# A change to a kernel

A Trainium2 kernel in raw Bass. Each change is traced through the code before it is run; then its result is given, and at the end why.

## The inputs

From the reference program:

~~~python
D_MODEL = 1024
BATCH = 1
SEQ = 256
DEPTH = 2
N_HEADS = 8
HEAD_DIM = 64
ATTN_WIDTH = N_HEADS * HEAD_DIM
CONV_WIDTH = 512
CONV_K = 31
DILATED_GROUPS = ((128, 1), (512, 4), (2048, 16))
BLK = 128
ROPE_THETA = 10000.0
N_EXPERT_GROUPS = 4
EXPERTS_PER_GROUP = 8
N_EXPERTS = N_EXPERT_GROUPS * EXPERTS_PER_GROUP
EXPERT_FF = 512
TOP_K_IN_GROUP = 2
MOE_BLOCK = 128
PLE_DIM = 256
EPS = 1e-6
NEG_INF = -1e30
W_IN_SPLITS = (ATTN_WIDTH, 2 * ATTN_WIDTH, 3 * ATTN_WIDTH,
               3 * ATTN_WIDTH + CONV_WIDTH, 3 * ATTN_WIDTH + 2 * CONV_WIDTH,
               3 * ATTN_WIDTH + 2 * CONV_WIDTH + D_MODEL)
W_IN_COLS = 3 * ATTN_WIDTH + 2 * CONV_WIDTH + 2 * D_MODEL
DEPTH_2 = 1
D_RNN = 1344
LRU_BLOCKS = 4
LRU_BLOCK_W = D_RNN // LRU_BLOCKS
CONV_W = 4
LRU_C = 8.0
N_HEADS_2 = 16
N_KV_GROUPS = 4
HEADS_PER_GROUP = N_HEADS_2 // N_KV_GROUPS
CMP_BLOCK = 32
CMP_STRIDE = 16
SEL_BLOCK = 64
N_SELECT = 16
WINDOW = 512
PHI_HIDDEN = 256
Q_BLOCK = 32
SEL_FORCED = 1e4
def setup_inputs(seed=0):
    out = dict(first_inputs(seed))
    for name, value in second_inputs(seed + 1).items():
        if name != "x":
            out[name + "_2"] = value
    return out
def setup_inputs(seed=0):
    import zlib
    import numpy as np
    out = dict(_drawn_inputs(seed))
    spreads = {}
    factors = {'b_route_group': 2.852,
     'gate_a_b_2': 8.0,
     'gate_x_b_2': 4.384,
     'phi_k_pe_2': 8.0,
     'phi_v_pe_2': 3.797,
     'q_norm_2': 8.0,
     'kc_norm_2': 8.0,
     'ks_norm_2': 8.0,
     'kw_norm_2': 8.0}
    for name, (base, spread) in spreads.items():
        noise = np.random.default_rng([zlib.crc32(name.encode()), seed]).standard_normal(out[name].shape)
        drawn = base * np.exp(spread * noise) if base else spread * noise
        out[name] = __import__('jax').numpy.asarray(drawn.astype(out[name].dtype))
    for name, factor in factors.items():
        out[name] = (out[name] * factor).astype(out[name].dtype)
    return out
~~~

## The kernel

This version passes the check below. Parts that the changes do not touch are left out, as marked.

~~~python
from contextlib import ExitStack
import concourse.bass as bass
import numpy as np
from concourse import mybir
F32 = mybir.dt.float32
U32 = mybir.dt.uint32
ALU = mybir.AluOpType
ACT = mybir.ActivationFunctionType
AX_X = mybir.AxisListType.X
P = 128
T = 256
TT = T // P
D = 1024
DC = D // P
BANK = 512
BANKS = 8
EPS = 1e-6
NEG = -1e30
DEPTH = 2
HEADS, HD = 8, 64
AW = HEADS * HD
AC = AW // P
CW = 512
CC = CW // P
TAPS = 31
# ... lines 26 to 32 stand in the diff
DILATED = ((128, 1), (512, 4), (2048, 16))
RNN, RP = 1344, 112
RC = RNN // RP
RBLOCKS = 4
# ... lines 37 to 42 left out
NCMP = (T - CMP) // STRIDE + 1
# ... lines 44 to 55 left out
C_ID, C_MASK, C_COS, C_SIN, C_HEAD, C_IOTA, C_SEEN = 0, 128, 512, 768, 1024, 1152, 1160
C_SLOT = C_SEEN + TT * NCMP
C_UPTO = C_SLOT + SLOTS
C_ONE = C_UPTO + P
C_COLS = C_ONE + P
# ... lines 61 to 94 left out
        self.eng, self.sem, self.n = eng, sem, 0
# ... lines 96 to 105 left out
def first_block_layer(nc, ctx, dram, const, keep, layer):
    R = 6
    def sb(name, shape, dt=F32):
        return ctx.enter_context(nc.sbuf_tensor("l_" + name, shape, dt))
    sems = []
    def sem(name):
        sems.append(ctx.enter_context(nc.semaphore("l_" + name)))
        return sems[-1]
    xT, hT, sq, eps, ones = keep["xT"], keep["hT"], keep["sq"], keep["eps"], keep["ones"]
    ps = keep["ps"]
    ident = const[:, C_ID:C_ID + P]
    ring = sb("ring", [P, R, 4096])
# ... lines 118 to 137 left out
    S = sb("S", [P, 2, 3 * P])
    E = sb("E", [P, 2, 3 * P])
    PT = sb("PT", [P, 2, 3 * P])
# ... lines 141 to 146 left out
    gate = sb("gate", [P, TT, EXPERTS + 2])
    place = sb("place", [P, TT, EXPERTS + 2])
    gate_over = sb("gate_over", [P, TT, EXPERTS])
    most = sb("most", [1, 1], U32)
    silu = sb("silu", [P, FC, T])
    hid = qk[:, 0]
    htok = gates_ab[:, 0].rearrange("p (t c) n -> p t (c n)", t=TT)
# ... lines 154 to 166 stand in the diff
        col[n] = at
        at += dram[n].shape[-1] // P
    n_rows = at
    TAP0 = 48
    def param(name, c):
        return par[:, col[name] + c:col[name] + c + 1]
    def tap(c, k):
# ... lines 174 to 184 stand in the diff
            if stage in ("score", "probT", "o"):
                banks[stage, i] = {"score": i % 3, "probT": 3 + i % 3, "o": 6 + i % 2}[stage]
            else:
                banks[stage, i] = n % BANKS
                n += 1
    def bank(stage, i=0):
        return ps[banks[stage, i]]
    exp_bank = ps.__getitem__
    filled = {s: sem("filled_" + s) for s in stages}
    emptied = {s: sem("emptied_" + s) for s in stages}
    landed = [sem(f"landed{i}") for i in range(R)]
    params_in = sem("params_in")
    dve_steps, act_steps = sem("dve_steps"), sem("act_steps")
    squares = {n: sem("squares_" + n) for n in ("mix", "ffn", "ple")}
    normed = {n: sem("normed_" + n) for n in ("mix", "ffn", "ple")}
    centred, conv_act, rope_raw = sem("centred"), sem("conv_act"), sem("rope_raw")
    conv_out = sem("conv_out")
# ... lines 202 to 209 stand in the diff
        return lambda: dram[name][lay, :, c0:c0 + n].rearrange("a (c p) n -> p (a c) n", p=P)
    def w_all(name):
        return lambda: dram[name][lay].rearrange("a (c p) n -> p (a c) n", p=P)
    cu0, cg0 = 3 * AW, 3 * AW + CW
    ga0, gb0 = cg0 + CW, cg0 + CW + D
    stream = [
        (w_cols("w_in", cu0), "cu", 2), (w_cols("w_in", cg0), "cg", 2),
        (w_cols("w_in", 0), "q", 2), (w_cols("w_in", AW), "k", 2), (w_cols("w_in", 2 * AW), "v", 2),
        (w_cols("w_in", ga0), "ga", 2), (w_cols("w_in", ga0 + BANK), "ga", 4),
        (w_cols("w_in", gb0), "gb", 2), (w_cols("w_in", gb0 + BANK), "gb", 4),
        (w_all("w_attn_out"), "y_a", 4), (w_all("w_conv_out"), "y_b", 4),
# ... lines 221 to 238 stand in the diff
        return slice(2 * b, 2 * b + 2)
    def flat(x):
        return x.rearrange("p c n -> p (c n)")
    def squares_and_root(act, name):
        for h in range(2):
            nc.scalar.activation(sq[:, 4 * h:4 * h + 4, :], xT[:, 4 * h:4 * h + 4, :], ACT.Square).then_inc(squares[name], 1)
# ... lines 245 to 263 left out
    def mean(pe, claim, name, src, chunks_, sem_ready, stage, step=4):
# ... lines 265 to 270 left out
    def project(claim, i, stage, n0, src, kc, cols=4):
# ... lines 272 to 277 left out
                                          src[:, k, :], start=(k == 0), stop=(k == kc - 1))
            mm.then_inc(filled[stage], 1)
    def over_block():
# ... lines 281 to 300 stand in the diff
                    for f in range(FC):
                        pe.wait_ge(emptied["gate_up"], e * 4 + (f + 1))
                        for half in range(2):
                            for k in range(DC):
                                mm = nc.tensor.matmul(ps[f][:, half * T:(half + 1) * T], slot(over_slots[half])[:, k, f * P:(f + 1) * P],
                                                      hT[:, k, :], start=(k == 0), stop=(k == DC - 1))
                        mm.then_inc(filled["gate_up"], 1)
                    pe.wait_ge(landed[2], (e + 1) * 16)
                    pe.wait_ge(emptied["gate_up"], e * 4 + 8)
                    for t in range(TT):
                        for half in range(2):
                            n = 2 * t + half
                            pe.wait_ge(emptied["down"], e * 4 + (n + 1))
# ... lines 314 to 317 left out
                            mm.then_inc(filled["down"], 1)
                pe.wait_ge(emptied["down"], EXPERTS * 4 + 4)
                for b in range(4):
                    for m in range(2):
                        for t in range(TT):
                            c = 2 * b + m
                            mm = nc.tensor.transpose(bank("turn", b)[:, m * T + t * P:m * T + (t + 1) * P],
                                                     yacc[:, t, c * P:(c + 1) * P], ident)
                    mm.then_inc(filled["turn"], 1)
            @block.gpsimd
            def _(pool):
                nc.gpsimd.memset(yacc, 0.0).then_inc(zeroed, 1)
            @block.scalar
# ... lines 331 to 337 stand in the diff
                vec = nc.vector
                dve.wait_ge(zeroed, 1)
                with dve.Fori(0, EXPERTS) as e:
                    for f in range(FC):
                        dve.wait_ge(silu_ready, e * 4 + (f + 1))
                        vec.tensor_tensor(hid[:, f, :], ps[f][:, T:2 * T], silu[:, f], ALU.mult).then_inc(emptied["gate_up"], 1)
                    dve.wait_ge(emptied["down"], e * 4 + 4)
# ... lines 345 to 351 stand in the diff
                for b in range(4):
                    dve.wait_ge(filled["turn"], b + 1)
                    x = flat(xT[:, chunks(b), :])
                    vec.tensor_tensor(x, x, bank("turn", b)[:], ALU.add)
    def ple_block():
        with nc.Block(no_gpsimd_drain=True) as block:
            @block.tensor
            def _(pe):
                claim, _ = claimer(pe)
# ... lines 361 to 380 left out
            def _(act):
                for h in range(2):
                    nc.scalar.activation(sq[:, 4 * h:4 * h + 4, :], xT[:, 4 * h:4 * h + 4, :], ACT.Square).then_inc(squares["ple"], 1)
                act.wait_ge(filled["pT"], 1)
                nc.scalar.copy(pT[:].rearrange("p c n -> p (c n)"), bank("pT")[:]).then_inc(emptied["pT"], 1)
# ... lines 386 to 392 left out
            def _(dve):
                step = Chain(dve, dve_steps)
                vec = nc.vector
                for b in range(4):
                    dve.wait_ge(filled["ple"], b + 1)
                    vec.tensor_copy(flat(gates_ab[:, 0, chunks(b), :]), bank("ple", b)[:]).then_inc(emptied["ple"], 1)
# ... lines 399 to 407 left out
    with nc.Block(no_gpsimd_drain=True) as block:
        @block.sync
        def _(sp):
            at = 0
            for n in names:
                k = dram[n].shape[-1] // P
                sp.dma_start(rows[at:at + k, :], dram[n][lay].rearrange("a (c p) -> (a c) p", p=P)).then_inc(params_in, 16)
                at += k
            sp.dma_start(taprows[:], dram["w_dw"][lay].rearrange("a k c -> (a k) c")).then_inc(params_in, 16)
            sp.dma_start(wroute[:, :, 0:GROUPS], dram["w_route_group"][lay].rearrange("a (c p) n -> p (a c) n", p=P)).then_inc(params_in, 16)
            sp.dma_start(wroute[:, :, GROUPS:], dram["w_route_expert"][lay].rearrange("a (c p) n -> p (a c) n", p=P)).then_inc(params_in, 16)
            sp.dma_start(broute[:, 0:GROUPS], dram["b_route_group"][lay]).then_inc(params_in, 16)
            sp.dma_start(broute[:, GROUPS:], dram["b_route_expert"][lay]).then_inc(params_in, 16)
            sp.dma_start(ptok[:], dram["p"][lay, 0].rearrange("a (t p) n -> p (a t) n", p=P)).then_inc(params_in, 16)
            for i, (src, _, _) in enumerate(stream):
                if i >= R:
                    _, stage, n = stream[i - R]
# ... lines 425 to 442 stand in the diff
                sp.wait_ge(landed[(N1 + j) % R], 16 * ((N1 + j) // R + 1))
        @block.tensor
        def _(pe):
            claim, last_in = claimer(pe)
            def weights(i):
                pe.wait_ge(landed[i % R], 16 * (i // R + 1))
# ... lines 449 to 478 left out
            def prob_t(h):
# ... lines 480 to 484 left out
                nc.tensor.transpose(out[:, T:3 * P], e[:, T:3 * P], ident).then_inc(filled["probT"], 1)
# ... lines 486 to 524 left out
            for b in range(4):
                out = claim("htok", b)
                t, half = b // 2, b % 2
                for c in range(4):
                    mm = nc.tensor.transpose(out[:, c * P:(c + 1) * P], hT[:, 4 * half + c, t * P:(t + 1) * P], ident)
                mm.then_inc(filled["htok"], 1)
            out = claim("place", 0)
            pe.wait_ge(mask_ready, 1)
            upto, one = const[:, C_UPTO:C_UPTO + P], const[:, C_ONE:C_ONE + P]
            nc.tensor.matmul(out[:, 0:EXPERTS], upto, gate_over[:, 0, :], start=True, stop=True)
            nc.tensor.matmul(out[:, EXPERTS:2 * EXPERTS], one, gate_over[:, 0, :], start=True, stop=False)
            nc.tensor.matmul(out[:, EXPERTS:2 * EXPERTS], upto, gate_over[:, 1, :], start=False, stop=True)
            nc.tensor.matmul(out[0:1, 2 * EXPERTS:3 * EXPERTS], one[:, 0:1], gate_over[:, 0, :], start=True, stop=False)
            nc.tensor.matmul(out[0:1, 2 * EXPERTS:3 * EXPERTS], one[:, 0:1], gate_over[:, 1, :], start=False, stop=True)\
                .then_inc(filled["place"], 1)
# ... lines 540 to 602 stand in the diff
            squares_and_root(act, "mix")
            for b in range(2):
                act.wait_ge(filled["cg"], b + 1)
                nc.scalar.activation(sig[:, b], bank("cg", b)[:], ACT.Sigmoid).then_inc(emptied["cg"], 1)
            for n, stage in enumerate(("q", "k")):
                for b in range(2):
# ... lines 609 to 615 left out
                    nc.scalar.copy(raw[:, b], src[:]).then_inc(rope_raw, 1)
            for t in range(TT):
                act.wait_ge(filled["v"], t + 1)
                nc.scalar.copy(v[:, t], bank("v", t)[:]).then_inc(emptied["v"], 1)
# ... lines 620 to 624 left out
            for h in range(HEADS + 1):
# ... lines 626 to 634 left out
                if h >= 1:
# ... lines 636 to 639 left out
                    nc.scalar.copy(PT[:, g % 2], bank("probT", g)[:, 0:3 * P]).then_inc(emptied["probT"], 1)
                    if g % 2 and g >= 3:
                        c = g // 2 - 1
                        act.wait_ge(filled["o"], 2 * c + 2)
                        nc.scalar.copy(attn[:, c, :], bank("o", c)[:, 0:T]).then_inc(emptied["o"], 1)
            act.wait_ge(filled["o"], HEADS)
            nc.scalar.copy(attn[:, AC - 1, :], bank("o", AC - 1)[:, 0:T]).then_inc(emptied["o"], 1)
# ... lines 647 to 652 left out
            act.wait_ge(emptied["w_out"], 4)
            squares_and_root(act, "ffn")
            for b in range(4):
                act.wait_ge(filled["htok"], b + 1)
                nc.scalar.copy(htok[:, b // 2, b % 2 * BANK:(b % 2 + 1) * BANK], bank("htok", b)[:]).then_inc(emptied["htok"], 1)
            act.wait_ge(lmax_ready, 1)
            for t in range(TT):
                nc.scalar.activation(rt[:, t, 4:8], logit[:, t, 0:GROUPS], ACT.Exp, bias=rt[:, t, 0:1],
# ... lines 661 to 684 stand in the diff
            vec = nc.vector
            step(vec.memset(u[:, :, 0:TAPS - 1], 0.0))
            step(vec.memset(one_row[:], 1.0))
            step(vec.memset(gate[:, :, EXPERTS:], 0.0))
            step(vec.memset(place[:, :, EXPERTS:], 0.0))
# ... lines 690 to 701 left out
            def taps(cs):
                for k in range(TAPS):
                    for c in cs:
# ... lines 705 to 709 left out
                        else:
                            vec.scalar_tensor_tensor(conv[:, c, :], x, tap(c, k), conv[:, c, :], ALU.mult, ALU.add).then_inc(conv_out, 1)
                    if k < TAPS - 1:
                        step.settle()
            def rope(n, stage):
                for b in range(2):
# ... lines 716 to 721 left out
                    vec.tensor_tensor(qk[:, n, chunks(b), :], a, r, ALU.add).then_inc(emptied[stage], 1)
# ... lines 723 to 726 left out
            for h in range(HEADS + 1):
                if h < HEADS:
# ... lines 729 to 732 left out
                    vec.scalar_tensor_tensor(s, bank("score", h)[:, 0:3 * P], HD ** -0.5, const[:, C_MASK:C_MASK + 3 * P],
                                             ALU.mult, ALU.add).then_inc(emptied["score"], 1)
# ... lines 735 to 783 left out
            dve.wait_ge(emptied["w_out"], 4)
            normalise(dve, step, "ffn")
            dve.wait_ge(filled["route"], 1)
            vec.tensor_copy(flat(logit[:]), bank("route")[:, 0:TT * ROUTES]).then_inc(emptied["route"], 1)
# ... lines 788 to 826 left out
            each(lambda t: vec.tensor_scalar(rt[:, t, 40:48], iota, rt[:, t, 28:29], rt[:, t, 30:31], ALU.is_equal, ALU.mult))
            each(lambda t: vec.tensor_scalar(rt[:, t, 48:56], iota, rt[:, t, 29:30], rt[:, t, 31:32], ALU.is_equal, ALU.mult))
            step(vec.tensor_tensor(rt[:, :, 40:48], rt[:, :, 40:48], rt[:, :, 48:56], ALU.add))
            step.settle()
            for g in range(GROUPS):
# ... lines 832 to 838 stand in the diff
            dve.wait_ge(mask_ready, 1)
            dve.wait_ge(filled["place"], 1)
            upto = bank("place")[:, 0:TT * EXPERTS].rearrange("p (t e) -> p t e", t=TT)
            step(vec.tensor_tensor(placed, upto, gate_over[:], ALU.mult))
            step(vec.tensor_reduce(top[0:1, 0, 0, 0:1], bank("place")[0:1, 2 * EXPERTS:3 * EXPERTS], AX_X, ALU.max))
            step.settle()
# ... lines 845 to 875 stand in the diff
        over_block()
    nc.end_ifs()
    clear(nc, sems)
# ... lines 879 to 881 left out
def second_block(nc, ctx, dram, const, keep, bias_rows, out):
    R = 3
    def sb(name, shape, dt=F32):
        return ctx.enter_context(nc.sbuf_tensor("b_" + name, shape, dt))
    sems = []
    def sem(name):
        sems.append(ctx.enter_context(nc.semaphore("b_" + name)))
        return sems[-1]
    xT, hT, sq, eps, ones, ps = (keep[k] for k in ("xT", "hT", "sq", "eps", "ones", "ps"))
    ident = const[:, C_ID:C_ID + P]
    ring = sb("ring", [P, R, 4096])
# ... lines 893 to 912 left out
    S, E, PT = soft[:, 0], soft[:, 1], soft[:, 2]
# ... lines 914 to 940 left out
    def hidden(c, n=1):
        reg = (region_x, region_c, region_g)[c // 12]
        return reg[:, c % 12 * T:(c % 12 + n) * T]
# ... lines 944 to 951 left out
    col, at = {}, 0
# ... lines 953 to 957 left out
    rcol, at = {}, 0
# ... lines 959 to 971 left out
    for stage, count in stages.items():
# ... lines 973 to 978 left out
    def bank(stage, i=0):
        return ps[banks[stage, i]]
    filled = {s: sem("filled_" + s) for s in stages}
    emptied = {s: sem("emptied_" + s) for s in stages}
    landed = [sem(f"landed{i}") for i in range(R)]
# ... lines 984 to 993 left out
    stream = []
# ... lines 995 to 998 left out
    for name, stage in (("gate_a_w_2", "lru_r"), ("gate_x_w_2", "lru_i")):
# ... lines 1000 to 1010 left out
    for name, stage in (("phi_k_w1_2", "hid_k"), ("phi_v_w1_2", "hid_v")):
        stream.append((dram[name][0].rearrange("(c p) n -> p c n", p=P), stage, 1))
    for name, stage in (("proj_b_2", "y_b"), ("w_out_2", "w_out")):
# ... lines 1014 to 1019 left out
    S_OF, at = {}, 0
    for i, (_, stage, _) in enumerate(stream):
        S_OF.setdefault(stage, i)
    mlp_slots = sem("mlp_slots")
    def slot(i):
        p, c, n = stream[i][0].shape
        return ring[0:p, i % R, 0:c * n].rearrange(three, c=c)
    with nc.Block(no_gpsimd_drain=True) as block:
        @block.sync
        def _(sp):
# ... lines 1030 to 1053 left out
            for i, (src, stage, n) in enumerate(stream):
# ... lines 1055 to 1057 left out
                if i >= R:
                    _, before, m = stream[i - R]
# ... lines 1060 to 1070 left out
            for b in range(4):
                sp.wait_ge(emptied["mlp_out"], b + 1)
                t, half = b // 2, b % 2
# ... lines 1074 to 1077 left out
        def _(pe):
# ... lines 1079 to 1086 left out
            def weights(i):
                pe.wait_ge(landed[i % R], 16 * (i // R + 1))
                return slot(i)
# ... lines 1090 to 1094 left out
                    mm = nc.tensor.matmul(out[:, 0:T], ones["D"][:], sq[:, c, :], start=(c == 0), stop=(c == DC - 1))
# ... lines 1096 to 1287 left out
            for s in range(8):
                w = weights(S_OF["mlp_out"] + s)
                pe.wait_ge(squared, 2 * s + 2)
                for k in range(4):
                    for b in range(4):
                        t, half = b // 2, b % 2
# ... lines 1294 to 1296 left out
            for b in range(4):
                t, half = b // 2, b % 2
# ... lines 1299 to 1303 left out
        def _(act):
# ... lines 1305 to 1346 left out
            flat = lambda x: x.rearrange("p c n -> p (c n)")
# ... lines 1348 to 1430 left out
        def _(dve):
            step = Chain(dve, dve_steps)
            vec = nc.vector
            flat = lambda x: x.rearrange("p c n -> p (c n)")
# ... lines 1435 to 1516 left out
                vec.scalar_tensor_tensor(dst, dst, param(name.removesuffix("_") + "_norm_2"), rstd[:, 0:k],
                                         ALU.mult, ALU.mult).then_inc(normed[name], 1)
# ... lines 1519 to 1575 left out
            for i in range(N + 1):
                if i < N:
# ... lines 1578 to 1581 left out
                    vec.scalar_tensor_tensor(s, bank("score", i)[:, 0:3 * P], HD ** -0.5, bias3[:, i // 2, :],
                                             ALU.mult, ALU.add).then_inc(emptied["score"], 1)
# ... lines 1584 to 1587 left out
                if i >= 1:
# ... lines 1589 to 1595 left out
                    vec.tensor_scalar(E[:, g, P:], E[:, g, P:], ssum[:, g, 1:2], None, ALU.mult).then_inc(probs_ready, 1)
            for b in range(4):
# ... lines 1598 to 1603 left out
                vec.tensor_tensor(y, y, x, ALU.add).then_inc(emptied["y_b"], 1)
            for b in range(4):
                dve.wait_ge(filled["w_out"], b + 1)
                x = flat(xT[:, 2 * b:2 * b + 2, :])
                vec.tensor_tensor(x, x, bank("w_out", b)[:], ALU.add).then_inc(emptied["w_out"], 1)
            dve.wait_ge(emptied["w_out"], 4)
            normalise("mlp", "norm_mlp_2", hT)
            for b in range(16):
                dve.wait_ge(emptied["mlp_in"], b + 1)
                x = stat[:, b % 2]
# ... lines 1614 to 1621 stand in the diff
    "proj_a", "proj_b", "w_out", "norm_mlp", "w_mlp_in", "w_mlp_out")]
def build(nc, dram, table, far, near, out):
    with ExitStack() as ctx:
        def sb(name, shape, dt=F32):
            return ctx.enter_context(nc.sbuf_tensor(name, shape, dt))
        keep = dict(xT=sb("xT", [P, DC, T]), hT=sb("hT", [P, DC, T]), sq=sb("sq", [P, DC, T]), eps=sb("eps", [P, 1]),
                    ones=dict(D=sb("ones_d", [P, P]), C=sb("ones_c", [P, P])))
        keep["ps"] = [ctx.enter_context(nc.psum_tensor(f"ps{i}", [P, BANK], F32)) for i in range(BANKS)]
        const = sb("const", [P, C_COLS])
        ps, xT = keep["ps"], keep["xT"]
        with ExitStack() as pro:
            xtok = pro.enter_context(nc.sbuf_tensor("xtok", [P, TT, D], F32))
            loaded, turned, copied = (pro.enter_context(nc.semaphore(n)) for n in ("loaded", "turned", "copied"))
            with nc.Block(no_gpsimd_drain=True) as block:
                @block.sync
                def _(sp):
                    sp.dma_start(xtok[:], dram["x"][0].rearrange("(t p) n -> p t n", p=P)).then_inc(loaded, 16)
                    sp.dma_start(const[:], table).then_inc(loaded, 16)
                @block.tensor
                def _(pe):
# ... lines 1642 to 1650 left out
                def _(dve):
# ... lines 1652 to 1654 left out
                    for b in range(4):
                        dve.wait_ge(turned, b + 1)
                        nc.vector.tensor_copy(xT[:, 2 * b:2 * b + 2, :].rearrange("p c n -> p (c n)"), ps[b][:]).then_inc(copied, 1)
            clear(nc, (loaded, turned, copied))
        with ExitStack() as one:
            with nc.Fori(0, DEPTH) as layer:
# ... lines 1661 to 1666 stand in the diff
    nc = _bacc.Bacc("TRN2", target_bir_lowering=False, num_devices=1)
# ... lines 1668 to 1673 stand in the diff
        dram[name] = nc.dram_tensor(f"in_{name}", a.shape, mybir.dt.from_np(a.dtype), kind="ExternalInput").ap()
    out = nc.dram_tensor("out_0", (1, T, D), F32, kind="ExternalOutput").ap()
    build(nc, dram, dram["table"], dram["far"], dram["near"], out)
    r = _run(nc, [arrays], core_ids=[0])
    return r.results[0]["out_0"]
~~~

## The check

Each version is built for the chip and then run in the instruction-level simulator with its race detector on. The run must end, and the outputs must be finite and agree with the reference within bounds. A version can fail by a data race, a semaphore race, a deadlock, NaN or inf, wrong values, a read of memory that it has not written, or a refusal by the build. The simulator fills memory that was never written with NaN and refuses most reads of bytes that still belong to an earlier tile.

## Change 1, to the kernel above

~~~diff
--- before.py
+++ after.py
@@ -26,7 +26,10 @@
 GROUPS, PER_GROUP, FF = 4, 8, 512
 EXPERTS = GROUPS * PER_GROUP
 FC = FF // P
-SLOTS = 64
+SLOTS = 32
+QUAD = P // SLOTS
+QUADS = EXPERTS // QUAD
+QUAD_SLABS = DC + FC
 PLE = 256
 ROUTES = GROUPS + EXPERTS
 W_IN_COLS = 3 * AW + 2 * CW + 2 * D
@@ -154,13 +157,14 @@
     yacc = htok
     spare = gates_ab[:, 1].rearrange("p c n -> p (c n)")
     y_slots = spare[:, 0:D]
-    x_slots = sq[:].rearrange("p c n -> p (c n)")[:, 0:DC * 2 * SLOTS].rearrange("p (c j s) -> p c j s", c=DC, j=2)
-    pick = spare[:, 1536:1792].rearrange("p (t j s) -> p t j s", t=TT, j=2)
-    pick_gate = spare[:, 1792:2048].rearrange("p (t j s) -> p t j s", t=TT, j=2)
-    put = S[:, 0, 0:T]
-    zrow = E[0:1].rearrange("p a n -> p (a n)")
-    hid_slots = hid.rearrange("p c n -> p (c n)")[:, 0:FC * SLOTS]
-    silu_slots = silu[:].rearrange("p c n -> p (c n)")[:, 0:FC * SLOTS]
+    flat_sq = sq[:].rearrange("p c n -> p (c n)")
+    x_slots = [flat_sq[:, DC * P * i:DC * P * (i + 1)].rearrange("p (c s) -> p c s", c=DC) for i in range(2)]
+    pick = spare[:, 1024:1280].rearrange("p (t j s) -> p t j s", t=TT, j=QUAD)
+    pick_gate = spare[:, 1280:1536].rearrange("p (t j s) -> p t j s", t=TT, j=QUAD)
+    put = [S[:].rearrange("p a n -> p (a n)")[:, T * i:T * (i + 1)] for i in range(2)]
+    silu_slots = silu[:].rearrange("p c n -> p (c n)")[:, 0:FF]
+    hid_slots = silu[:].rearrange("p c n -> p (c n)")[:, FF:2 * FF]
+    hidT = hid.rearrange("p c n -> p (c n)")[:, 0:FC * P].rearrange("p (f s) -> p f s", f=FC)
     names = ("norm_mix", "b_dw", "ln_conv_g", "ln_conv_b", "b_conv_out", "norm_ffn", "norm_ple")
     col, at = {}, 0
     for n in names:
@@ -174,11 +178,11 @@
         return par[:, TAP0 + c * TAPS + k:TAP0 + c * TAPS + k + 1]
     stages = dict(params=1, mean_mix=1, cu=2, cg=2, q=2, k=2, v=2, ga=4, gb=4, score=HEADS, probT=HEADS,
                   o=AC, y_a=4, ln_mean=1, ln_var=1, y_b=4, w_out=4, mean_ffn=1, route=1,
-                  htok=4, place=1, slots_x=2, slots_gate=2, slots_up=2, slots_down=2, slots_put=1,
+                  htok=4, place=1,
                   gate_up=FC, down=4, turn=4, pT=1, ple=4, mean_ple=1, ple_gate=4)
     banks, n = {}, 0
     for stage, count in stages.items():
-        if stage in ("gate_up", "down") or stage.startswith("slots"):
+        if stage in ("gate_up", "down"):
             n = 0
             continue
         for i in range(count):
@@ -202,8 +206,10 @@
     ln_done = sem("ln_done")
     smax_ready, exps_ready, probs_ready = sem("smax_ready"), sem("exps_ready"), sem("probs_ready")
     silu_ready = sem("silu_ready")
-    mask_ready, pick_ready, pick_gate_ready, combined = (sem(n) for n in ("mask_ready", "pick_ready", "pick_gate_ready", "combined"))
-    place_steps, zeroed = sem("place_steps"), sem("zeroed")
+    mask_ready, pick_ready, pick_gate_ready, zeroed = (sem(n) for n in ("mask_ready", "pick_ready", "pick_gate_ready", "zeroed"))
+    x_filled, x_copied, put_filled, put_copied = (sem(n) for n in ("x_filled", "x_copied", "put_filled", "put_copied"))
+    slab_used, gu_silu, hid_ready, turned_hid, hidT_ready = (sem(n) for n in ("slab_used", "gu_silu", "hid_ready", "turned_hid", "hidT_ready"))
+    y_left, y_right, part_filled, part_added = (sem(n) for n in ("y_left", "y_right", "part_filled", "part_added"))
     lmax_ready, lexp_ready, pair_ready, pexp_ready = sem("lmax"), sem("lexp"), sem("pair"), sem("pexp")
     lay = bass.ds(layer, 1)
     def w_cols(name, c0, n=BANK):
@@ -221,18 +227,14 @@
         (w_cols("w_out", 0), "w_out", 2), (w_cols("w_out", BANK), "w_out", 4),
     ]
     N0 = len(stream)
-    TURNS = EXPERTS // 2
-    PER_TURN = 6
-    N1 = N0 + PER_TURN * TURNS
+    N1 = N0 + QUAD_SLABS * QUADS
     over_slots = [N1 + 3 + j for j in range(3)]
     tail = [(w_cols("w_ple_gate", 0), "ple_gate", 2), (w_cols("w_ple_gate", BANK), "ple_gate", 4),
             (w_all("w_ple_proj"), "ple", 4)]
     def slot(i, rows_=DC, part=P):
         return ring[0:part, i % R].rearrange("p (c n) -> p c n", c=rows_)
-    def expert_weights(e, j):
-        name = ("w_exp_gate", "w_exp_up", "w_exp_down")[j % 3]
-        w = dram[name][lay, bass.ds(e * 2 + j // 3, 1)].rearrange("a b (c p) n -> p (a b c) n", p=P)
-        return w, (FC if j % 3 == 2 else DC)
+    def slab(q, j):
+        return dram["experts"][lay, q, j].rearrange("a p n -> p (a n)")
     def wide(x, n=2):
         return x.unsqueeze(1).broadcast_to([P, n, T])
     def chunks(b):
@@ -281,20 +283,21 @@
         with nc.Block(no_gpsimd_drain=True) as block:
             @block.sync
             def _(sp):
-                def load(e, j):
-                    w = dram[("w_exp_gate", "w_exp_up", "w_exp_down")[j]][lay, bass.ds(e, 1)]
-                    sp.dma_start(slot(over_slots[j], FC if j == 2 else DC), w.rearrange("a b (c p) n -> p (a b c) n", p=P))\
-                        .then_inc(landed[j], 16)
-                for j in range(3):
-                    load(0, j)
-                with sp.Fori(1, EXPERTS) as e:
-                    for j in range(3):
-                        sp.wait_ge(filled["down" if j == 2 else "gate_up"], e * 4)
-                        load(e, j)
+                def load(q, m, j):
+                    one = dram["experts"][lay, bass.ds(q, 1), :, :, m * D:(m + 1) * D].rearrange("a b j p n -> p (a b j) n")
+                    w = one[:, DC:] if j == 2 else one[:, 0:DC, j * FF:(j + 1) * FF]
+                    sp.dma_start(slot(over_slots[j], FC if j == 2 else DC), w).then_inc(landed[j], 16)
+                with sp.Fori(0, QUADS) as q:
+                    for m in range(QUAD):
+                        for j in range(3):
+                            sp.wait_ge(filled["down" if j == 2 else "gate_up"], q * (4 * QUAD) + (m * 4 + 4))
+                            load(q, m, j)
             @block.tensor
             def _(pe):
                 pe.sem_inc(emptied["gate_up"], 4)
                 pe.sem_inc(emptied["down"], 4)
+                pe.sem_inc(filled["gate_up"], 4)
+                pe.sem_inc(filled["down"], 4)
                 with pe.Fori(0, EXPERTS) as e:
                     pe.wait_ge(landed[0], (e + 1) * 16)
                     pe.wait_ge(landed[1], (e + 1) * 16)
@@ -331,7 +334,7 @@
             def _(act):
                 with act.Fori(0, EXPERTS) as e:
                     for f in range(FC):
-                        act.wait_ge(filled["gate_up"], e * 4 + (f + 1))
+                        act.wait_ge(filled["gate_up"], e * 4 + (f + 5))
                         nc.scalar.activation(silu[:, f], ps[f][:, 0:T], ACT.Silu).then_inc(silu_ready, 1)
             @block.vector
             def _(dve):
@@ -345,7 +348,7 @@
                     for t in range(TT):
                         for half in range(2):
                             n = 2 * t + half
-                            dve.wait_ge(filled["down"], e * 4 + (n + 1))
+                            dve.wait_ge(filled["down"], e * 4 + (n + 5))
                             y = yacc[:, t, half * BANK:(half + 1) * BANK]
                             vec.scalar_tensor_tensor(y, ps[4 + n][:], gate_over[:, t, bass.ds(e, 1)], y,
                                                      ALU.mult, ALU.add).then_inc(emptied["down"], 1)
@@ -425,18 +428,17 @@
                     sp.wait_ge(filled[stage], n)
                 s = src()
                 sp.dma_start(slot(i, s.shape[1]), s).then_inc(landed[i % R], 16)
-            for j in range(PER_TURN):
-                _, stage, n = stream[N0 + j - R]
-                sp.wait_ge(filled[stage], n)
-                s, k = expert_weights(0, j)
-                sp.dma_start(slot(N0 + j, k), s).then_inc(landed[(N0 + j) % R], 16)
-            with sp.Fori(1, TURNS) as e:
-                for j in range(PER_TURN):
-                    sp.wait_ge(filled["slots_" + ("gate", "up", "down")[j % 3]], (e - 1) * 2 + (j // 3 + 1))
-                    s, k = expert_weights(e, j)
-                    sp.dma_start(slot(N0 + j, k), s).then_inc(landed[(N0 + j) % R], 16)
+            for q in range(QUADS):
+                for j in range(QUAD_SLABS):
+                    i = N0 + q * QUAD_SLABS + j
+                    if i - R < N0:
+                        _, stage, n = stream[i - R]
+                        sp.wait_ge(filled[stage], n)
+                    else:
+                        sp.wait_ge(slab_used, i - R - N0 + 1)
+                    sp.dma_start(ring[:, i % R], slab(q, j)).then_inc(landed[i % R], 16)
             for j, (src, _, _) in enumerate(tail):
-                sp.wait_ge(filled["slots_" + ("gate", "up", "down")[j]], 2 * TURNS - 1)
+                sp.wait_ge(slab_used, N1 + j - R - N0 + 1)
                 s = src()
                 sp.dma_start(slot(N1 + j, s.shape[1])[:, :, 0:s.shape[2]], s).then_inc(landed[(N1 + j) % R], 16)
             for j in range(len(tail)):
@@ -540,63 +542,79 @@
             for b in range(BANKS):
                 st, n = last_in.pop(b)
                 pe.wait_ge(emptied[st], n + 1)
-            bank_x, bank_gu, banks_y, banks_out = ps[0], ps[1], ps[2:4], ps[4:8]
-            def gather(half):
-                for c in range(DC // 2):
-                    for t in range(TT):
-                        k = half * (DC // 2) + c
-                        mm = nc.tensor.matmul(bank_x[:, c * 2 * SLOTS:(c + 1) * 2 * SLOTS], htok[:, t, k * P:(k + 1) * P],
-                                              pick[:, t].rearrange("p j s -> p (j s)"), start=(t == 0), stop=(t == TT - 1))
-                mm.then_inc(filled["slots_x"], 1)
-            def gate_up(e, j):
-                for n, stage in enumerate(("slots_gate", "slots_up")):
-                    i = N0 + 3 * j + n
-                    pe.wait_ge(landed[i % R], (e + (i // R + 1)) * 16)
-                    for f in range(FC):
-                        for k in range(DC):
-                            mm = nc.tensor.matmul(bank_gu[:, (n * FC + f) * SLOTS:(n * FC + f + 1) * SLOTS], slot(i)[:, k, f * P:(f + 1) * P],
-                                                  x_slots[:, k, j], start=(k == 0), stop=(k == DC - 1))
-                    mm.then_inc(filled[stage], 1)
-            def down(e, j):
-                i = N0 + 3 * j + 2
-                pe.wait_ge(landed[i % R], (e + (i // R + 1)) * 16)
+            gate_bank, up_bank, y_banks, side_banks, part_banks = ps[0], ps[1], ps[2:4], ps[4:6], ps[6:8]
+            def gather(q):
+                pe.wait_ge(pick_ready, q + 1)
                 for half in range(2):
-                    for f in range(FC):
-                        mm = nc.tensor.matmul(banks_y[half][j * SLOTS:(j + 1) * SLOTS, :], hid_slots[:, f * SLOTS:(f + 1) * SLOTS],
-                                              slot(i, FC)[:, f, half * BANK:(half + 1) * BANK], start=(f == 0), stop=(f == FC - 1))
-                mm.then_inc(filled["slots_down"], 1)
-            pe.wait_ge(zeroed, 1)
-            for b in banks_out:
-                nc.tensor.matmul(b[:], zrow[:, 0:P], zrow[:, P:P + BANK], start=True, stop=False)
+                    for c in range(DC // 2):
+                        for t in range(TT):
+                            k = half * (DC // 2) + c
+                            mm = nc.tensor.matmul(side_banks[half][:, c * P:(c + 1) * P], htok[:, t, k * P:(k + 1) * P],
+                                                  pick[:, t].rearrange("p j s -> p (j s)"), start=(t == 0), stop=(t == TT - 1))
+                    mm.then_inc(x_filled, 1)
+                pe.wait_ge(pick_gate_ready, q + 1)
+                pe.wait_ge(x_copied, 2 * q + 1)
+                for t in range(TT):
+                    mm = nc.tensor.transpose(side_banks[0][:, t * P:(t + 1) * P], pick_gate[:, t].rearrange("p j s -> p (j s)"), ident)
+                mm.then_inc(put_filled, 1)
+            def combine(q):
+                pe.wait_ge(put_copied, q + 1)
+                pe.wait_ge(y_left, q + 1)
+                pe.wait_ge(y_right, q + 1)
+                for b in range(4):
+                    n = 4 * q + b
+                    if n >= 2:
+                        pe.wait_ge(part_added, n - 1)
+                    for m in range(2):
+                        c = 2 * b + m
+                        mm = nc.tensor.matmul(part_banks[b % 2][:, m * T:(m + 1) * T], y_slots[:, c * P:(c + 1) * P], put[q % 2],
+                                              start=True, stop=True)
+                    mm.then_inc(part_filled, 1)
+            def gate_up(q, c):
+                i = N0 + q * QUAD_SLABS + c
+                weights(i)
+                for out, n0 in ((gate_bank, 0), (up_bank, FF)):
+                    for j in range(QUAD):
+                        js = slice(SLOTS * j, SLOTS * (j + 1))
+                        mm = nc.tensor.matmul(out[js, :], x_slots[q % 2][:, c, js], ring[:, i % R, j * D + n0:j * D + n0 + FF],
+                                              start=(c == 0), stop=(c == DC - 1))
+                mm.then_inc(slab_used, 1)
+            def down(q, f):
+                i = N0 + q * QUAD_SLABS + DC + f
+                weights(i)
+                for half in range(2):
+                    for j in range(QUAD):
+                        js = slice(SLOTS * j, SLOTS * (j + 1))
+                        mm = nc.tensor.matmul(y_banks[half][js, :], hidT[:, f, js], ring[:, i % R, j * D + half * BANK:j * D + (half + 1) * BANK],
+                                              start=(f == 0), stop=(f == FC - 1))
+                mm.then_inc(slab_used, 1)
             pe.wait_ge(emptied["htok"], 4)
-            pe.wait_ge(pick_ready, 1)
             gather(0)
-            pe.wait_ge(emptied["slots_x"], 1)
-            gather(1)
-            with pe.Fori(0, TURNS) as e:
-                pe.wait_ge(emptied["slots_x"], e * 2 + 2)
-                gate_up(e, 0)
-                pe.wait_ge(pick_gate_ready, e + 1)
-                for t in range(TT):
-                    mm = nc.tensor.transpose(bank_x[:, t * P:(t + 1) * P], pick_gate[:, t].rearrange("p j s -> p (j s)"), ident)
-                mm.then_inc(filled["slots_put"], 1)
-                pe.wait_ge(emptied["slots_up"], e * 2 + 1)
-                down(e, 0)
-                gate_up(e, 1)
-                pe.wait_ge(emptied["slots_put"], e + 1)
-                pe.wait_ge(pick_ready, e + 2)
-                gather(0)
-                pe.wait_ge(emptied["slots_up"], e * 2 + 2)
-                down(e, 1)
-                pe.wait_ge(emptied["slots_x"], e * 2 + 3)
-                gather(1)
-                pe.wait_ge(emptied["slots_down"], e + 1)
+            for q in range(QUADS):
+                pe.wait_ge(x_copied, 2 * q + 2)
+                if q:
+                    pe.wait_ge(hid_ready, q)
                 for c in range(DC):
-                    nc.tensor.matmul(banks_out[c // 2][:, c % 2 * T:(c % 2 + 1) * T], y_slots[:, c * P:(c + 1) * P],
-                                     put, start=False, stop=False)
-            for b in banks_out:
-                mm = nc.tensor.matmul(b[:], zrow[:, 0:P], zrow[:, P:P + BANK], start=False, stop=True)
-            mm.then_inc(combined, 1)
+                    gate_up(q, c)
+                    if c == 0 and q:
+                        combine(q - 1)
+                if q < QUADS - 1:
+                    if q:
+                        pe.wait_ge(hidT_ready, q)
+                    gather(q + 1)
+                pe.wait_ge(hid_ready, q + 1)
+                if q < QUADS - 1:
+                    pe.wait_ge(x_copied, 2 * q + 4)
+                for f in range(FC):
+                    mm = nc.tensor.transpose(side_banks[1][:, f * P:(f + 1) * P], hid_slots[:, f * P:(f + 1) * P], ident)
+                mm.then_inc(turned_hid, 1)
+                pe.wait_ge(hidT_ready, q + 1)
+                if q:
+                    pe.wait_ge(y_left, q)
+                    pe.wait_ge(y_right, q)
+                for f in range(FC):
+                    down(q, f)
+            combine(QUADS - 1)
         @block.scalar
         def _(act):
             step = Chain(act, act_steps)
@@ -661,24 +679,26 @@
                                      accum_out=rt[:, t, 1:2]).then_inc(lexp_ready, 1)
             act.wait_ge(pair_ready, 1)
             nc.scalar.activation(rt[:, :, 21:22], rt[:, :, 20:21], ACT.Exp).then_inc(pexp_ready, 1)
-            def slots_x(half):
-                nc.scalar.copy(x_slots[:, half * 4:(half + 1) * 4].rearrange("p c j s -> p (c j s)"), ps[0][:])\
-                    .then_inc(emptied["slots_x"], 1)
-            def gate():
-                nc.scalar.activation(silu_slots, ps[1][:, 0:FC * SLOTS], ACT.Silu).then_inc(silu_ready, 1)
-            for half in range(2):
-                act.wait_ge(filled["slots_x"], half + 1)
-                slots_x(half)
-            with act.Fori(0, TURNS) as e:
-                act.wait_ge(filled["slots_up"], e * 2 + 1)
-                gate()
-                act.wait_ge(filled["slots_put"], e + 1)
-                nc.scalar.copy(put, ps[0][:, 0:T]).then_inc(emptied["slots_put"], 1)
-                act.wait_ge(filled["slots_up"], e * 2 + 2)
-                gate()
+            def gathered(q):
                 for half in range(2):
-                    act.wait_ge(filled["slots_x"], e * 2 + (3 + half))
-                    slots_x(half)
+                    act.wait_ge(x_filled, 2 * q + half + 1)
+                    nc.scalar.copy(x_slots[q % 2][:, half * 4:(half + 1) * 4].rearrange("p c s -> p (c s)"), ps[4 + half][:]).then_inc(x_copied, 1)
+                act.wait_ge(put_filled, q + 1)
+                if q >= 2:
+                    act.wait_ge(part_filled, 4 * (q - 1))
+                nc.scalar.copy(put[q % 2], ps[4][:, 0:T]).then_inc(put_copied, 1)
+            gathered(0)
+            for q in range(QUADS):
+                act.wait_ge(slab_used, q * QUAD_SLABS + DC)
+                nc.scalar.activation(silu_slots, ps[0][:], ACT.Silu).then_inc(gu_silu, 1)
+                if q < QUADS - 1:
+                    gathered(q + 1)
+                act.wait_ge(turned_hid, q + 1)
+                nc.scalar.copy(hidT.rearrange("p f s -> p (f s)"), ps[5][:]).then_inc(hidT_ready, 1)
+                act.wait_ge(slab_used, (q + 1) * QUAD_SLABS)
+                if q:
+                    act.wait_ge(part_filled, 4 * q)
+                nc.scalar.copy(y_slots[:, 0:BANK], ps[2][:]).then_inc(y_left, 1)
         @block.vector
         def _(dve):
             step = Chain(dve, dve_steps)
@@ -832,7 +852,6 @@
                 for t in both:
                     step(vec.tensor_scalar(gate[:, t, g * PER_GROUP:(g + 1) * PER_GROUP], rt[:, t, 40:48],
                                            rt[:, t, 24 + g:25 + g], None, ALU.mult))
-            vec.memset(zrow, 0.0).then_inc(zeroed, 1)
             step.settle()
             own, placed = gate[:, :, 0:EXPERTS], place[:, :, 0:EXPERTS]
             vec.tensor_scalar(gate_over[:], own, 0.0, None, ALU.is_gt).then_inc(mask_ready, 1)
@@ -845,31 +864,32 @@
             vec.tensor_copy(most[:], top[0:1, 0, 0, 0:1]).then_inc(emptied["place"], 1)
             step(vec.scalar_tensor_tensor(gate_over[:], placed, float(SLOTS), own, ALU.is_gt, ALU.mult))
             step.settle()
-            ids = const[:, C_SLOT:C_SLOT + SLOTS].unsqueeze(1).unsqueeze(1).broadcast_to([P, TT, 2, SLOTS])
-            def pair(x, at):
-                return x[:, :, at].unsqueeze(3).broadcast_to([P, TT, 2, SLOTS])
-            vec.tensor_tensor(pick, ids, pair(place, slice(0, 2)), ALU.is_equal).then_inc(pick_ready, 1)
-            dve.wait_ge(pick_ready, 1)
-            vec.tensor_tensor(pick_gate, pick, pair(gate, slice(0, 2)), ALU.mult).then_inc(pick_gate_ready, 1)
-            def hidden():
-                vec.tensor_tensor(hid_slots, ps[1][:, FC * SLOTS:2 * FC * SLOTS], silu_slots, ALU.mult).then_inc(emptied["slots_up"], 1)
-            with dve.Fori(0, TURNS) as e:
-                dve.wait_ge(silu_ready, e * 2 + 1)
-                hidden()
-                dve.wait_ge(filled["slots_x"], e * 2 + 2)
-                dve.wait_ge(filled["slots_put"], e + 1)
-                vec.tensor_tensor(pick, ids, pair(place, bass.ds(e * 2 + 2, 2)), ALU.is_equal).then_inc(pick_ready, 1)
-                dve.wait_ge(pick_ready, e + 2)
-                vec.tensor_tensor(pick_gate, pick, pair(gate, bass.ds(e * 2 + 2, 2)), ALU.mult).then_inc(pick_gate_ready, 1)
-                dve.wait_ge(silu_ready, e * 2 + 2)
-                hidden()
-                dve.wait_ge(filled["slots_down"], e * 2 + 2)
-                step(vec.tensor_copy(y_slots[:, 0:BANK], ps[2][:]))
-                vec.tensor_copy(y_slots[:, BANK:], ps[3][:]).then_inc(emptied["slots_down"], 1)
-            dve.wait_ge(combined, 1)
-            for b in range(4):
-                x = flat(xT[:, chunks(b), :])
-                vec.tensor_tensor(x, x, ps[4 + b][:], ALU.add)
+            ids = const[:, C_SLOT:C_SLOT + SLOTS].unsqueeze(1).unsqueeze(1).broadcast_to([P, TT, QUAD, SLOTS])
+            def quad_of(x, q):
+                return x[:, :, QUAD * q:QUAD * (q + 1)].unsqueeze(3).broadcast_to([P, TT, QUAD, SLOTS])
+            def choose(q):
+                if q:
+                    dve.wait_ge(x_filled, 2 * q)
+                    dve.wait_ge(put_filled, q)
+                vec.tensor_tensor(pick, ids, quad_of(place, q), ALU.is_equal).then_inc(pick_ready, 1)
+                dve.wait_ge(pick_ready, q + 1)
+                vec.tensor_tensor(pick_gate, pick, quad_of(gate, q), ALU.mult).then_inc(pick_gate_ready, 1)
+            def add_parts(q):
+                for b in range(4):
+                    dve.wait_ge(part_filled, 4 * q + b + 1)
+                    x = flat(xT[:, chunks(b), :])
+                    vec.tensor_tensor(x, x, ps[6 + b % 2][:], ALU.add).then_inc(part_added, 1)
+            choose(0)
+            for q in range(QUADS):
+                if q < QUADS - 1:
+                    choose(q + 1)
+                if q:
+                    add_parts(q - 1)
+                dve.wait_ge(gu_silu, q + 1)
+                vec.tensor_tensor(hid_slots, ps[1][:], silu_slots, ALU.mult).then_inc(hid_ready, 1)
+                dve.wait_ge(slab_used, (q + 1) * QUAD_SLABS)
+                vec.tensor_copy(y_slots[:, BANK:], ps[3][:]).then_inc(y_right, 1)
+            add_parts(QUADS - 1)
     clear(nc, sems)
     count = nc.values_load(most[0:1, 0:1], min_val=0, max_val=T)
     with nc.If(count > SLOTS):
@@ -1614,8 +1634,8 @@
                 vec.tensor_tensor(hidden(2 * b, 2), x, x, ALU.mult).then_inc(squared, 1)
     return sems
 _INS = ["x", "p", "norm_mix", "w_in", "w_dw", "b_dw", "ln_conv_g", "ln_conv_b", "w_attn_out", "w_conv_out", "b_conv_out",
-        "w_out", "norm_ffn", "w_route_group", "b_route_group", "w_route_expert", "b_route_expert", "w_exp_gate",
-        "w_exp_up", "w_exp_down", "norm_ple", "w_ple_proj", "w_ple_gate", "norm_final"]
+        "w_out", "norm_ffn", "w_route_group", "b_route_group", "w_route_expert", "b_route_expert",
+        "norm_ple", "w_ple_proj", "w_ple_gate", "norm_final"]
 _INS += [n + "_2" for n in (
     "norm_mix", "w_in", "conv_w", "conv_b", "gate_a_w", "gate_a_b", "gate_x_w", "gate_x_b", "lru_lambda", "phi_k_pe",
     "phi_k_w1", "phi_k_w2", "phi_v_pe", "phi_v_w1", "phi_v_w2", "q_norm", "kc_norm", "ks_norm", "kw_norm", "rel_bias",
@@ -1661,6 +1681,11 @@
                 clear(nc, first_block_layer(nc, one, dram, const, keep, layer))
         with ExitStack() as two:
             second_block(nc, two, dram, const, keep, nc.dram_tensor("bias_rows", (H2, P, SKEW), F32).ap(), out)
+def expert_slabs(w_gate, w_up, w_down):
+    gu = np.stack([np.asarray(w_gate), np.asarray(w_up)], axis=-2)
+    gu = gu.reshape(DEPTH, QUADS, QUAD, DC, P, 2 * FF).transpose(0, 1, 3, 4, 2, 5)
+    dn = np.asarray(w_down).reshape(DEPTH, QUADS, QUAD, FC, P, D).transpose(0, 1, 3, 4, 2, 5)
+    return np.concatenate([gu, dn], axis=2).reshape(DEPTH, QUADS, QUAD_SLABS, P, QUAD * D)
 def kernel(**inputs):
     import concourse.bacc as _bacc
     from concourse.bass_utils import run_bass_kernel_spmd as _run
@@ -1668,6 +1693,7 @@
     arrays, dram = {}, {}
     tables = dict(zip(("table", "far", "near"), constants()))
     tables["off"] = np.full((1, H2), NEG, np.float32)
+    tables["experts"] = expert_slabs(inputs["w_exp_gate"], inputs["w_exp_up"], inputs["w_exp_down"])
     for name, a in [(n, inputs[n]) for n in _INS] + list(tables.items()):
         a = np.ascontiguousarray(a)
         arrays[f"in_{name}"] = a
~~~

### Trace

1. The diff hunk by hunk.
 - Constants: SLOTS 64→32, QUAD = 4, QUADS = 8, QUAD_SLABS = 12. C_UPTO and C_ONE shift with SLOTS.
 - Views: x_slots becomes two halves of sq, pick and pick_gate move inside `spare`, put becomes two views of S, hid_slots moves into silu, hidT sits in hid, zrow is gone.
 - Stages: five slots_* stages are removed. Semaphores: thirteen new ones, `combined` and `place_steps` removed.
 - Stream: experts come from one DRAM table "experts" as slabs, and N1 = 13 + 96 = 109 as before.
 - over_block: loads run in a Fori over quads, filled gate_up and down are pre-raised by 4, and reader thresholds gain 4.
 - SP: unrolled slab loads paced by slab_used.
 - PE, ACT, DVE: the expert phase is unrolled over q = 0..7. PSUM: ps0 gate, ps1 up, ps2-3 y, ps4-5 side, ps6-7 parts.
 - Host: expert_slabs, and the _INS names are dropped.

2. Are shapes and layout right? `gu` is (2,8,4,8,128,1024), transposed to (2,8,8,128,4,1024); `dn` becomes (2,8,4,128,4,1024). Concatenated on axis 2 this gives 12 slabs of [128, 4096], and a ring slot is 4096 wide. Expert j sits at columns j*D, gate at +0 and up at +FF, which matches `j * D + n0`. Down reads `j * D + half * BANK`. The layout holds.

3. Views. sq holds 2048 columns and x_slots takes 2×1024. The silu buffer holds 1024: silu_slots 0:512, hid_slots 512:1024. put takes 0:256 and 256:512 of the 768 in S. pick is 2·4·32 = 256 at 1024:1280, pick_gate 1280:1536. Nothing overlaps y_slots 0:1024. Whether an omitted line uses spare 1024:1536 or `place_steps` cannot be seen.

4. Are four groups in one bank legal? `out[js, :]` starts at partitions 0, 32, 64, 96, one quadrant each, all open over c = 0..7. The Trainium skill's PSUM page says a start clears bits per bank and written quadrant, and that groups in different quadrants are independent. M = 32 fills each quadrant. The sums accumulate correctly. In gather, each column group closes before the next start, so clearing the bits is harmless.

5. Ring. Slab i waits `slab_used, i - R - N0 + 1`; for i = 19 that is 1, meaning slab 0 (slot 13%6 = 1 = 19%6) was consumed. Tail j waits 91+j and overwrites slab 90+j in slots 1, 2, 3. Over slots are 112..114, i.e. 4, 5, 0. Each landed semaphore has only one DMA in flight, because PE waited for the previous one before raising slab_used.

6. over_block counts. Expert e = 4q+m waits for 4e+4; the pre-raise of 4 plus 4 per expert gives exactly that. The first matmul increment needs landed, which needs the pre-raise, so the increments cannot swap. ACT's `e * 4 + (f + 5)` and DVE's `n + 5` agree. Loads slice j*FF for gate and up and `one[:, DC:]` for down: [P,4,1024]. Fine.

7. Gate, up and hid. ACT reads ps0 after slab_used 12q+8, DVE reads ps1 after gu_silu q+1, and PE's next gate_up waits `hid_ready, q`. hid_slots is rewritten by DVE after gu_silu, itself after PE's previous transposes. hidT: ACT writes after turned_hid q+1, which follows down(q-1) in PE order. All ordered.

8. Parts and y. combine number n waits part_added n-1, so bank n-2's add is done. put[q%2] is rewritten after part_filled 4(q-1), which is combine(q-2) complete. y_slots left waits part_filled 4q; the right half waits slab_used (q+1)*12, after combine(q-1) in PE order. down waits y_left and y_right q. No waiting cycle appears: in loop q, PE needs add_parts(q-1), which DVE reaches after choose(q+1), and choose needs only gather(q), done in loop q-1.

9. Side bank ps4 is used twice per gather: for x columns, then for the put transposes. The transposes wait `x_copied, 2 * q + 1`, so they are safe. What orders the next gather against ACT's `nc.scalar.copy(put[q % 2], ps[4][:, 0:T]).then_inc(put_copied, 1)`?
 - Only combine waits put_copied, and combine(q) runs in loop q+1, after gather(q+1) in loop q.
 - For q ≥ 1, `pe.wait_ge(hidT_ready, q)` precedes gather(q+1). ACT's program puts gathered(q) in loop q-1, before hidT copy q-1, so hidT_ready = q implies that the put copy of q is done. Example q = 3: hidT_ready 3 follows gathered(3). Closed.
 - For q = 0 the `if q:` skips that wait. It has to be followed by hand.

10. First trip. PE: gather(0) ends with put_filled 1. Then x_copied ≥ 2, which ACT raises before the put copy. gate_up(0, 0..7) waits only landed; SP behind it waits early filled stages and slab_used, never ACT's put copy. No combine at c == 0 because q is 0. Then gather(1) waits `pick_ready, 2`. DVE raises that in choose(1) after x_filled 2 and put_filled 1, both PE increments. PE then writes ps4 columns 0:512. ACT meanwhile has the put copy reading ps4 0:256, released by put_filled 1.

11. Could another path carry the copy's completion? The ACT instructions after it are silu 0 (gu_silu 1) and gathered(1). PE meets gu_silu only through hid_ready 1, waited after gather(1). DVE waits gu_silu 1 after choose(1). The wait `x_copied, 2 * q + 1` with q = 1 is inside gather(1), after its writes to ps4. So nothing orders ACT's read of ps4 with PE's write of the same bytes. In practice 64 matmuls stand between them, so values would likely be right, but time is not an order. It is also the same bank and quadrants, which the PSUM page says must be semaphore-guarded.

12. ps5 at q = 0: its last reader is the x copy, x_copied 2, already waited. The transposes of hid wait x_copied 2q+4. Clean.

13. Weighing. Arithmetic, layout, counts and liveness hold on the printed lines. The one fault is the missing order at q = 0 between the put copy out of ps4 and gather(1) into ps4, present on every schedule as an unordered pair. A detector that tracks order should report it in the first layer; one that needs actual overlap in time might miss it. The forecast is a data race.

Verdict before the run: it fails with a data race (chance of passing: 27 in 100).

### Result

The version failed with a data race.

~~~text
PsumBankConflict: PSUM bank conflict (core 0): PE WRITE(ps4) and the earlier Activation READ(ps4) both use PSUM bank 4, partitions 0-31, and nothing orders them: the earlier instruction is Activation instruction #81 and engine PE is only synchronized with Activation instructions through #80.
Prior Instruction I-2865 : ACT TensorCopy wait:S[l_put_filled]>=1 out=[dt.float32@l_S_set:[[768, 128], [1, 256]]] in=[dt.float32@ps4_set:[[512, 128], [1, 256]]]  update:S[l_put_copied]++1
Current Instruction I-1571 :  PE Matmult wait:S[l_pick_ready]>=2 out=[dt.float32@ps4_set:[[512, 128], [1, 128]]] in=[dt.float32@l_gates_ab_set+3072:[[4096, 128], [1, 128]], dt.float32@l_gates_ab_set:[[4096, 128], [1, 128]]] start_tensor_calc=True stop_tensor_calc=False tile_size=(128, 128) tile_position=(0, 0) 
~~~

## Trying a fix

Steps 9 to 11 found it: Activation's I-2865 is the q = 0 put copy, waiting for l_put_filled 1, and PE's I-1571 is the first ps4 write of gather(1), waiting for l_pick_ready 2. PE knows Activation only through #80, the copy is #81; a wait for put_copied before the gather is missing.

~~~diff
--- before.py
+++ after.py
@@ -602,4 +602,5 @@
                     if q:
                         pe.wait_ge(hidT_ready, q)
+                    pe.wait_ge(put_copied, q + 1)
                     gather(q + 1)
                 pe.wait_ge(hid_ready, q + 1)
~~~

The count q + 1 is reached exactly when gathered(q) has copied put out of ps4, so gather(q + 1) now follows that read on every trip. No waiting cycle appears: the copy needs put_filled q + 1 and, from q = 2, combine(q - 2), both earlier in PE's program. The other banks and views trace as ordered. What remains is a fault in left-out lines or in values that the first race hid. Chance of passing: 85 in 100.

The patched version passed the check.

The run confirms that the wait orders gather(1) behind the put copy, and that no second fault shows in this check; the patched version was not run on a chip. The patch cures the fault. From q = 1 on, `hidT_ready` already implied the wait, so it adds no new order there. It gives up only the unordered overlap of that copy with gather(1). The wait could equally stand inside `gather`, for q above 0.

## Why change 1 failed

The deciding rule is that of the Trainium skill's PSUM page: two engines on one bank and quadrant need a semaphore between them.

Before the change, `pe.wait_ge(emptied["slots_put"], e + 1)` stood before the loop's next `gather(0)` and supplied that order on every trip. The change dropped it.

An overlap on a chip would raise a collision and could spoil the read. But 64 matmuls stand between, so whether they would overlap is not settled (not run).

The trace in hindsight. The cause was reached as it happened. Steps 9 to 11 decided it and hold. The recounts hold too: 13 new semaphores, N1 = 109, 64 matmuls in the first `gate_up` pass, tail waits 91+j. Step 13 left open whether the detector needs overlap in time; its words "nothing orders them" settle that it tracks order. Step 3 left spare 1024:1536 and `place_steps` to unseen lines; the patched version passes with both unchanged, so neither fails this check.

To carry over. When waits are dropped or stand under a condition such as `if q:`, follow the trips that skip them by hand for every PSUM bank or buffer that is used again. Check that some chain of waits, through the last reader's own semaphore or, for a compute read, that of a later compute instruction or drain of its engine, carries that read's completion to the next writer.
